# A change to a kernel

A Trainium2 kernel in raw Bass. Each change is traced through the code before it is run; then its result is given, and at the end why.

## The inputs

From the reference program:

~~~python
D_MODEL = 1024
BATCH = 1
SEQ = 1024
DEPTH = 1
HEAD_DIM = 64
Q_BLOCK = 128
CONV_WIDTH = 3
CONV_CH = 256
DSA_HEADS = 4
IDX_HEADS = 4
IDX_DIM = 64
DSA_TOPK_MAX = 256
FOX_HEADS = 4
SWA_HEADS = 4
SWA_KV_HEADS = 2
WINDOW = 128
N_BRANCH = 4
BRANCH_WIDTH = 256
D_FF = -(-8 * D_MODEL // (3 * 256)) * 256
RMS_EPS = 1e-6
N_MOD = 6
IN_SIZES = (
    CONV_CH, CONV_CH, CONV_CH,
    DSA_HEADS * HEAD_DIM, HEAD_DIM, HEAD_DIM,
    IDX_HEADS * IDX_DIM, IDX_DIM, IDX_HEADS,
    FOX_HEADS * HEAD_DIM, FOX_HEADS * HEAD_DIM, FOX_HEADS * HEAD_DIM, FOX_HEADS,
    SWA_HEADS * HEAD_DIM, SWA_KV_HEADS * HEAD_DIM, SWA_KV_HEADS * HEAD_DIM,
    N_BRANCH * D_MODEL,
)
IN_WIDTH = sum(IN_SIZES)
kernel_name = "hybrid_gated_parallel_mixers"
_drawn_inputs = setup_inputs
def setup_inputs(seed: int = 0) -> dict:
    key = jax.random.key(seed)
    ks = jax.random.split(key, 16)
    nrm = lambda k, shape, s: jax.random.normal(k, shape, jnp.float32) * s
    return {
        "x": nrm(ks[0], (BATCH, SEQ, D_MODEL), 1.0),
        "c": nrm(ks[1], (BATCH, D_MODEL), 1.0),
        "w_ada": nrm(ks[2], (DEPTH, D_MODEL, N_MOD * D_MODEL), 0.5 * D_MODEL ** -0.5),
        "b_ada": nrm(ks[3], (DEPTH, N_MOD * D_MODEL), 0.02),
        "norm_g": 1.0 + nrm(ks[4], (DEPTH, 4, D_MODEL), 0.05),
        "w_in": nrm(ks[5], (DEPTH, D_MODEL, IN_WIDTH), D_MODEL ** -0.5),
        "conv_w": nrm(ks[6], (DEPTH, CONV_WIDTH, CONV_CH), CONV_WIDTH ** -0.5),
        "fox_bias": 2.0 + nrm(ks[7], (DEPTH, FOX_HEADS), 0.5),
        "swa_sinks": nrm(ks[8], (DEPTH, SWA_HEADS), 0.5),
        "w_branch": nrm(ks[9], (DEPTH, N_BRANCH, BRANCH_WIDTH, D_MODEL), BRANCH_WIDTH ** -0.5),
        "w_o": nrm(ks[10], (DEPTH, D_MODEL, D_MODEL), D_MODEL ** -0.5),
        "w_gate": nrm(ks[11], (DEPTH, D_MODEL, D_FF), D_MODEL ** -0.5),
        "w_up": nrm(ks[12], (DEPTH, D_MODEL, D_FF), D_MODEL ** -0.5),
        "w_down": nrm(ks[13], (DEPTH, D_FF, D_MODEL), D_FF ** -0.5),
    }
def setup_inputs(seed=0):
    import zlib
    import numpy as np
    out = dict(_drawn_inputs(seed))
    spreads = {}
    factors = {'fox_bias': 2.905, 'swa_sinks': 8.0}
    for name, (base, spread) in spreads.items():
        noise = np.random.default_rng([zlib.crc32(name.encode()), seed]).standard_normal(out[name].shape)
        drawn = base * np.exp(spread * noise) if base else spread * noise
        out[name] = __import__('jax').numpy.asarray(drawn.astype(out[name].dtype))
    for name, factor in factors.items():
        out[name] = (out[name] * factor).astype(out[name].dtype)
    return out
~~~

## The kernel

This version passes the check below. Parts that the changes do not touch are left out, as marked.

~~~python
from contextlib import ExitStack, contextmanager
import concourse.bass as bass
from concourse import mybir
F32 = mybir.dt.float32
F32R = mybir.dt.float32r
BF16 = mybir.dt.bfloat16
ALU = mybir.AluOpType
ACT = mybir.ActivationFunctionType
P = 128
D = 1024
L = 1024
KT = D // P
TT = L // P
HALF = 512
HD = 64
HEADS = 4
BW = 256
BT = BW // P
# ... lines 19 to 29 left out
VN = 456
T_IDX, T_CONV, T_FOX, T_SWA, T_AFS = 0, 3, 9, 13, 16
# ... lines 32 to 35 left out
GT = (KT + BT) * P
PIECES = (0, 3, 1, 5, 2, 4)
SLOTS = 6
OPERANDS, STEPS = 18, 14
STEP_BANK = (0, 1, 0, 1, 2, 3, 1)
STEP_NEW = (True, True, False, False, True, True, True)
WO_BANK = (0, 2, 4, 6, 2, 0, 4, 6)
NORM_BANK = (0, 4, 6, 2, 0, 2, 4, 6)
WO_TOGETHER = 3
FFN_FIRST = (0, 1, 3, 5, 2, 4)
ADA_LATE = [(chunk, k) for k in range(KT) for chunk in (2, 3, 4)] + [(2, KT)] + [(5, k) for k in range(KT + 1)]
ADA_G1, ADA_ALL = 2 * KT + 3 * KT + 1, 2 * KT + 4 * KT + 2
ADA_CUT = (0, 4, 8, 12, 16, 20, 25, 29, 34)
# ... lines 49 to 54 stand in the diff
    def mark(self, ins):
        ins.then_inc(self.sem, 1)
        self.k += 1
    def wait(self):
        self.eng.wait_ge(self.sem, self.base + self.k)
    def then_wait(self, ins):
        self.mark(ins)
        self.wait()
# ... lines 63 to 70 left out
def build(nc, x, w_z, w_v, w_gates, w_o, w_ffn, w_ada, cols, rows, per_head, consts, window_bias, distance, out):
    with ExitStack() as ctx:
        def sb(name, shape, dt=F32):
            return ctx.enter_context(nc.sbuf_tensor(name, shape, dt))
        def sem(name):
            return ctx.enter_context(nc.semaphore(name))
# ... lines 77 to 82 left out
        raw = sb("raw", [P, 2, GT])
# ... lines 84 to 86 left out
        region_b = sb("region_b", [P, 8 * L])
        region_c_at = nc.sbuf_base
        region_c = sb("region_c", [P, 2 * L])
# ... lines 90 to 96 left out
        silu_c = sb("silu_c", [P, KT])
        mod_col = sb("mod_col", [P, 4, KT])
# ... lines 99 to 104 left out
        neg = sb("neg", [P, 2, 4])
# ... lines 106 to 115 left out
        h_f = nc.alloc_sbuf_tensor_at("h_f", [P, 2, KT, L], F32, offset=h_t_at)
        w_f = nc.alloc_sbuf_tensor_at("w_f", [P, 4 * GT], F32, offset=w_t_at)
        y_f = nc.alloc_sbuf_tensor_at("y_f", [P, 2, 2, BT, L], F32, offset=y_t_at)
        ya_back = nc.alloc_sbuf_tensor_at("ya_back", [P, BT, L], F32, offset=y_t_at + BT * L * 4)
        ps = ctx.enter_context(nc.psum_tensor("ps", [P, 8, HALF], F32))
        ya_dram = nc.dram_tensor("ya_dram", (P, BT, L), F32, kind="Internal").ap()
        key_dram = nc.dram_tensor("key_dram", (HD, 2, L), F32, kind="Internal").ap()
        mix_dram = nc.dram_tensor("mix_dram", (P, KT, L), F32, kind="Internal").ap()
        x1_dram = nc.dram_tensor("x1_dram", (P, TT, D), F32, kind="Internal").ap()
        ident, tri, upper, ones, minus = (const[:, i, :] for i in range(5))
        c_col, g0_col, g2_col = col_pack[:, 0:8], col_pack[:, 8:16], col_pack[:, 16:24]
        bias_col = [col_pack[:, 24 + 8 * i:32 + 8 * i] for i in range(4)]
        conv_w = col_pack[:, 56:62].rearrange("p (c k) -> p c k", c=2)
        fox_b, sinks = head_pack[:, 0:4], head_pack[:, 4:8]
        h_hi, h_lo = h_t[:, 0], h_t[:, 1]
# ... lines 131 to 135 left out
        conv_z = region_a[:, 4 * L:4 * L + L + 2]
        vn = region_b[:, 0:TT * VN].rearrange("p (t n) -> p t n", t=TT)
        sc_at, at = {}, TT * VN
        for b in range(KB0, TT):
            sc_at[b] = region_b[:, at:at + (b + 1) * P]
# ... lines 141 to 151 stand in the diff
        sig = region_d[:, 0:HALF]
        prj = region_d[:, HALF:L]
# ... lines 154 to 156 left out
        def y_lo(buf):
            return y_t[:, buf, 1]
# ... lines 159 to 165 stand in the diff
                  T_IDX + 1: ("q", (ys[2], ys[3]), (lo_c[1], lo_c[1])),
                  T_IDX + 2: ("keys of two", (ys[4], ys[6]), (ys[5], ys[7])),
# ... lines 168 to 178 left out
        waste = w_t[:, :, :, D:GT]
        w_flat = w_t[:, :, :, :].rearrange("p a b n -> p (a b n)")
        slot_of = [w_flat[:, n * L:(n + 1) * L] for n in range(SLOTS - 1)] + [slot_c[:, :]]
        slot_hi, slot_lo = [s[:, 0:HALF] for s in slot_of], [s[:, HALF:L] for s in slot_of]
        slot_f = [w_f[:, n * L + HALF:(n + 1) * L] for n in range(SLOTS - 1)] + [region_c[:, HALF:L]]
# ... lines 184 to 198 left out
        def quarter(a, f, half):
            return a[:, f, half * HALF:(half + 1) * HALF]
        LATE = ((0, 0), (1, 0), (1, 1), (0, 1))
        PAIR = ((0, 1), (2, 0))
        def operand(n):
            if n >= 14:
                return raw_at[1 + (n - 14) % 2][:, (n - 14) // 2 * HALF:(n - 14) // 2 * HALF + HALF]
# ... lines 206 to 209 left out
            src = raw_at[b if s in (4, 5) else a]
            return src[:, HALF:L] if s in (2, 4, 6) else src[:, 0:HALF]
        def count(i, per, k, ahead=0):
            return i * per + (per * (ahead - 1) + k)
# ... lines 214 to 219 stand in the diff
        s_rows = sem("s_rows")
        s_xt = [sem(f"s_xt{t}") for t in range(TT)]
# ... lines 222 to 228 stand in the diff
        s_vw_lo = [sem("s_vw_lo0"), sem("s_vw_lo1")]
        s_silu = sem("s_silu")
        s_mod = sem("s_mod")
        s_root = sem("s_root")
        s_norm = sem("s_norm")
        s_ht = sem("s_ht")
        s_hval = sem("s_hval")
        s_hval_act = sem("s_hval_act")
        pool_order = sem("pool_order")
        s_h_hi = sem("s_h_hi")
        s_h = sem("s_h")
        s_v = sem("s_v")
# ... lines 241 to 352 left out
        def stack_parts(T):
            _, hi, lo = stacks[T]
            return list(zip(rows_of, hi, lo))
# ... lines 356 to 362 left out
        def width(T):
            return GT if gate_tiles(T) else D
        branch_buf = {"A": 0, "F": 1, "S": 0, "D": 1}
# ... lines 366 to 368 left out
        def _(sp):
            sp.dma_start(col_pack[:, :], cols).then_inc(s_pack, 16)
            sp.dma_start(head_pack[:, :], per_head).then_inc(s_pack, 16)
# ... lines 372 to 378 stand in the diff
                if T >= 2:
                    sp.wait_ge(s_w_lo, T - 1 + i * step)
# ... lines 381 to 395 stand in the diff
                    sp.wait_ge(s_z_lo, lo_halves(T_CONV))
                    for i, place in enumerate((stacks[T_IDX + 2][1][1], stacks[T_IDX + 2][2][1])):
# ... lines 398 to 426 left out
                sp.dma_start(z[:, dt], mix_dram[:, dt, :]).then_inc(s_refill[dt >= 4], 16)
            for row in range(2):
# ... lines 429 to 440 stand in the diff
            for j, m in enumerate(FFN_FIRST):
                if j == 4:
# ... lines 443 to 479 left out
        def _(pe):
# ... lines 481 to 484 left out
            def tile_half(o, slot, half, k0=0, n=KT, m_hi=h_hi, m_lo=h_lo, read=None, between=None):
                for k in range(n):
                    w = slice((k0 + k) * P, (k0 + k + 1) * P)
                    c = slice(half * HALF, (half + 1) * HALF)
                    mm = product(o, w_t[:, slot, 0, w], w_t[:, slot, 1, w], m_hi[:, k, c], m_lo[:, k, c],
                                 k == 0, k == n - 1)
                    if read is not None:
                        mm.then_inc(read, 1)
                    if between is not None:
                        between(k)
                return mm
# ... lines 496 to 502 stand in the diff
                mm.then_inc(s_ht, 1)
            def norm_x1(t):
                pe.wait_ge(s_norm, TT + t + 1)
                for k in range(KT):
                    mm = pe.matmul(ps[:, NORM_BANK[t] + k // 4, (k % 4) * P:(k % 4 + 1) * P],
# ... lines 508 to 543 stand in the diff
                    pe.wait_ge(s_z_lo, lo_halves(T - 1) + half + 1)
                tile_half(ps[:, half, :], T % 2, half).then_inc(s_z, 1)
# ... lines 546 to 549 left out
            def wo_part(t, half, k):
                hi, lo = wo_at[k]
                tok, c = slice(t * P, (t + 1) * P), slice(half * HALF, (half + 1) * HALF)
                mm = product(ps[:, WO_BANK[t] + half, :], h_hi[:, k, tok], h_lo[:, k, tok], hi[:, c], lo[:, c],
                             k == 0, k == KT - 1)
                if k == KT - 1:
                    mm.then_inc(s_z, 1)
            def wo_tokens(t):
                for half in range(2):
# ... lines 559 to 573 stand in the diff
                for r, b, h in score_units(n):
                    if r == 0:
                        pe.wait_ge(s_z_lo, lo_halves(T_CONV))
# ... lines 577 to 582 stand in the diff
                        c1 = min(c0 + HALF, (b + 1) * P)
                        mm = stack_product(logits_ps(r)[:, c0:c1], T_IDX + h // 2, idx_keys, h,
                                           slice(b * P, (b + 1) * P), slice(c0, c1))
                    mm.then_inc(s_s, 1)
            r = HEADS * (TT - KB0)
            def forget_sums(h0):
                for j in range(2):
# ... lines 590 to 592 left out
                    for c in range(2):
                        mm = pe.matmul(ps[:, 4 + 2 * j + c, :], minus, lg[j][:, c * HALF:(c + 1) * HALF],
                                       start=True, stop=True)
                    mm.then_inc(s_fp, 1)
            def logits(u):
# ... lines 598 to 602 left out
                if kind == "swa":
                    for hh in range(HEADS):
                        pp = slice((hh // 2) * HD, (hh // 2 + 1) * HD)
                        c0 = 0 if b else P
                        mm = pe.matmul(o[:, hh * 2 * P + c0:(hh + 1) * 2 * P], z[pp, hh % 2, q],
# ... lines 608 to 623 left out
                mm.then_inc(s_logit, 1)
# ... lines 625 to 754 left out
            def row_sums(j):
                for c in range(2):
                    mm = pe.matmul(ps[:, 4 + 2 * j + c, :], ones, ada_sum2[:, 3 * j, c * HALF:(c + 1) * HALF],
                                   start=True, stop=True)
                mm.then_inc(s_row_sums, 1)
            pe.wait_ge(s_ada_used, ADA_G1)
            row_sums(0)
            def column_sums(k):
                for c in range(2):
                    mm = pe.matmul(ps[:, 7, c * KT + k:c * KT + k + 1], ada_sum2[:, 1 + c, k * P:(k + 1) * P],
                                   ones[:, 0:1], start=True, stop=True)
                if k == KT - 1:
                    mm.then_inc(s_mod, 1)
            gate_tile(T_WO - 1, 1, read=s_h_read, between=column_sums)
            for k in range(KT):
# ... lines 770 to 779 left out
                else:
                    for t in range(WO_TOGETHER):
                        for half in range(2):
# ... lines 783 to 792 stand in the diff
            wo_tokens(4)
            pe.wait_ge(s_x1, 3)
# ... lines 795 to 811 left out
            def first_half(j, half):
# ... lines 813 to 820 left out
                for k in range(KT):
                    w = slice(k * P, (k + 1) * P)
                    mm = product(ps[:, 2 * up + n % 2, :], hi[:, w], lo[:, w], h_hi[:, k, c], h_lo[:, k, c],
                                 k == 0, k == KT - 1)
                mm.then_inc(s_z, 1)
            def down_product(bank, t, c):
# ... lines 827 to 831 left out
                mm.then_inc(s_y, 1)
# ... lines 833 to 890 left out
            pe.wait_ge(s_h, 4 * TT)
# ... lines 892 to 899 left out
        def _(act):
            order = Order(act, act_order)
            def split_hi(T, i=0, step=0, n=None):
                act.wait_ge(s_raw[T % 2], 16 * (T // 2 + 1) + i * (8 * step))
                if T >= 2:
                    act.wait_ge(s_z, 2 * (T - 1) + i * (2 * step))
                n = n or width(T)
                act.activation(w_t[:, T % 2, 0, 0:n], raw[:, T % 2, 0:n], ACT.Copy).then_inc(s_w_hi, 1)
            def z_half(T, half):
# ... lines 909 to 911 left out
                if T in stacks:
                    c = slice(half * HALF, (half + 1) * HALF)
# ... lines 914 to 917 left out
                    for rows_, dst, _ in stack_parts(T):
                        ins = act.activation(dst[rows_, c], ps[rows_, half, :], ACT.Copy, scale=stack_scale(T))
                    ins.then_inc(s_zf, 1)
# ... lines 921 to 925 left out
                dst, scale = z_dest(T, half)
                act.activation(dst, ps[:, half, :], ACT.Copy, scale=scale).then_inc(s_zf, 1)
            def z_group(T0, n):
                for T in range(T0, T0 + n):
                    z_half(T, 0)
# ... lines 931 to 943 stand in the diff
                return ps[:, b:b + 2, :].rearrange("p a n -> p (a n)")
            def roots(c0, c1, s):
                act.activation(root[:, c0:c1], stat[:, c0:c1], ACT.Sqrt, scale=1.0 / D,
                               bias=eps[:, 0:1]).then_inc(s, 1)
# ... lines 948 to 956 stand in the diff
                roots(t, t + 1, s_root)
            def v_out(t):
                act.wait_ge(s_v, t + 1)
# ... lines 960 to 977 stand in the diff
            order.then_wait(act.activation(lf[:, 1, :], lf[:, 1, :], ACT.Exp, scale=-1.0))
            act.activation(lf[:, 1, :], lf[:, 1, :], ACT.Ln, bias=ones[:, 0:1]).then_inc(s_fln, 1)
            z_group(T_IDX, T_CONV - T_IDX)
# ... lines 981 to 989 left out
            def group_hi(u):
# ... lines 991 to 994 left out
                dst, src = group_turned(u, y_hi(1))
                act.activation(dst, src, ACT.Copy).then_inc(s_o_hi, 1)
# ... lines 997 to 1059 left out
            def mix_hi(dt):
                act.wait_ge(s_mix, MIX0 + 6 * KT + 2 * (dt + 1))
                act.wait_ge(s_h_read, dt + 1)
                act.activation(h_hi[:, dt], z[:, dt], ACT.Copy).then_inc(s_mix_hi, 1)
# ... lines 1064 to 1070 left out
            act.activation(y_hi(0), y_s, ACT.Copy).then_inc(s_ys_hi, 1)
# ... lines 1072 to 1091 left out
            def first_split(j):
# ... lines 1093 to 1096 left out
                dst = w_t[:, T % 2, 0, 0:D] if j < 2 else wide_a[:, 2 * (j - 2)]
                act.activation(dst, raw[:, T % 2, 0:D], ACT.Copy).then_inc(s_w_hi, 1)
# ... lines 1099 to 1102 left out
                square_sum(o_banks(t).rearrange("p a (b n) -> p a b n", b=2), TT + t, waste)
                roots(TT + t, TT + t + 1, s_oroot)
            def x1_root(t):
# ... lines 1106 to 1121 stand in the diff
            for t in range(1, WO_TOGETHER):
                o_root(t)
# ... lines 1124 to 1148 left out
            def slot_split(i, n, ahead=0):
# ... lines 1150 to 1158 left out
                act.activation(slot_hi[n % SLOTS], operand(n), ACT.Copy).then_inc(s_slot_hi, 1)
            def first_term(i, g):
                act.wait_ge(s_step, count(i, STEPS, 7 * g + 1))
                act.activation(quarter(act_lo if g else act_hi, 1, 0), ps[:, 4 * g, :], ACT.Copy).then_inc(s_first, 1)
# ... lines 1163 to 1220 left out
            def t_hi(T):
                act.wait_ge(s_t_sum[T], 1)
                act.activation(t_of[T][0], t_f_of[T][1], ACT.Copy).then_inc(s_t_hi[T], 1)
# ... lines 1224 to 1249 left out
        def _(pool):
            order = Order(pool, pool_order)
            pool.memset(eps[:, :], EPS).then_inc(s_mix, 1)
            def split_lo(T, i=0, step=0, n=None):
                n = n or width(T)
                pool.wait_ge(s_w_hi, T + 1 + i * step)
                pool.tensor_tensor(w_t[:, T % 2, 1, 0:n], raw[:, T % 2, 0:n],
                                   w_t[:, T % 2, 0, 0:n].bitcast(F32), ALU.subtract).then_inc(s_w_lo, 1)
            def h_lo_part(v):
                pool.wait_ge(s_h_hi, v + 1)
                t, kh = (v // 2) % TT, v % 2
# ... lines 1261 to 1275 stand in the diff
                    pool.wait_ge(s_zf, 2 * T + 2)
                    moves = [(hi[i], hi[i], i) for i in range(2)]
# ... lines 1278 to 1280 left out
                for dst, src, i in moves:
                    pool.dma_start(dst[rows_of[1 - i]], src[rows_of[i]]).then_inc(s_moved[T], 16)
# ... lines 1283 to 1300 left out
            def gate_tile(T, dt, first, i=0):
                for half in range(2):
# ... lines 1303 to 1305 left out
                    if first:
                        pool.tensor_tensor(mix, sig, prj, ALU.mult).then_inc(s_mix, 1)
                    else:
                        order.then_wait(pool.tensor_tensor(sig, sig, prj, ALU.mult))
                        pool.tensor_tensor(mix, mix, sig, ALU.add).then_inc(s_mix, 1)
# ... lines 1311 to 1431 left out
            def first_a_lo(n):
                c = slice(n // 2 * HALF, (n // 2 + 1) * HALF)
                pool.wait_ge(s_a_hi, n + 1)
                pool.tensor_tensor(y_lo(0)[:, n % 2, c], act2[n % 2], y_hi(0)[:, n % 2, c].bitcast(F32),
                                   ALU.subtract).then_inc(s_a_lo, 1)
            for n in range(3):
                first_a_lo(n)
            for n in range(14, 18):
                c, f = (n - 14) // 2, n % 2
                pool.wait_ge(s_slot_hi, n - 13)
                pool.tensor_tensor(slot_lo[n % SLOTS], raw[:, (T_FFN + 4 + f) % 2, c * HALF:(c + 1) * HALF],
                                   slot_hi[n % SLOTS].bitcast(F32), ALU.subtract).then_inc(s_slot_lo, 1)
# ... lines 1444 to 1450 left out
            for t in range(TT - 1):
                pool.wait_ge(s_y_norm, t + 1)
                pool.tensor_tensor(x1[:, t], x1[:, t], z[:, t], ALU.add).then_inc(s_final, 1)
        @block.vector
        def _(dve):
            order = Order(dve, dve_order)
# ... lines 1457 to 1486 stand in the diff
                    dve.wait_ge(s_ht, TT + t - 1)
                dve.tensor_scalar(diag[:, t % 2, :], ident, rstd[:, col:col + 1], None, ALU.mult) \
# ... lines 1489 to 1516 stand in the diff
            dve.scalar_tensor_tensor(lf[:, 1, :], lf[:, 0, :], -1.0, lf[:, 0, :], ALU.mult, ALU.max) \
               .then_inc(s_fabs, 1)
            dve.wait_ge(s_fln, 1)
            order.then_wait(dve.scalar_tensor_tensor(lf[:, 2, :], lf[:, 0, :], 0.0, lf[:, 1, :], ALU.min,
                                                     ALU.subtract))
            def stack_lo_half(T, half):
                c = slice(half * HALF, (half + 1) * HALF)
# ... lines 1524 to 1526 left out
                for rows_, hi, lo in stack_parts(T):
                    ins = dve.scalar_tensor_tensor(lo[rows_, c], ps[rows_, half, :], stack_scale(T),
                                                   hi[rows_, c].bitcast(F32), ALU.mult, ALU.subtract)
                ins.then_inc(s_z_lo, 1)
# ... lines 1531 to 1535 left out
            def top_k(blocks, n):
                order.wait()
# ... lines 1538 to 1549 left out
            for b in range(KB0, TT):
                n = (b + 1) * P
                for h in range(HEADS):
# ... lines 1553 to 1559 left out
                    ins.then_inc(s_score, 1)
# ... lines 1561 to 1637 left out
            def biased(u):
# ... lines 1639 to 1664 left out
                dve.tensor_scalar(neg[:, s, 0:1], mx[:, s, 0:1], -1.0, None, ALU.mult).then_inc(s_neg, 1)
# ... lines 1666 to 1700 left out
            for b in range(KB0, TT):
                order.mark(dve.tensor_scalar(sc_at[b], sc_at[b], TAKEN / 2, -BIG, ALU.is_gt, ALU.mult))
            for T in range(T_DSA, T_GD):
                stack_lo(T)
            order.wait()
            dve.wait_ge(s_table, 32)
            dve.wait_ge(s_spill, 16 * (KT - 1))
            attention(U_DSA, HEADS * TT)
            for late, (chunk, k) in enumerate(ADA_LATE):
                ada(2 * KT + late, k, ada_sum2[:, chunk - 2])
            dve.wait_ge(s_rows, 32)
            def g_rows(j):
                dve.wait_ge(s_row_sums, j + 1)
# ... lines 1714 to 1720 stand in the diff
                dve.tensor_tensor(h_lo[:, dt], z[:, dt], h_hi[:, dt].bitcast(F32), ALU.subtract).then_inc(s_mix_lo, 1)
            g_rows(1)
            dve.wait_ge(s_g_row, 2)
            def residual(t):
# ... lines 1725 to 1727 left out
                order.then_wait(dve.reciprocal(rstd[:, c:c + 1], root[:, c:c + 1]))
                order.then_wait(dve.scalar_tensor_tensor(o, o, rstd[:, c:c + 1], g_row[0], ALU.mult, ALU.mult))
                dve.tensor_tensor(x1[:, t], o, x1[:, t], ALU.add).then_inc(s_x1, 1)
            def second_norm(t):
                dve.wait_ge(s_root, TT + t + 1)
                c = 2 * TT + t
                order.then_wait(dve.reciprocal(rstd[:, c:c + 1], root[:, c:c + 1]))
# ... lines 1735 to 1747 left out
            def first_product(n):
                dve.wait_ge(s_silu2, n + 1)
                dve.wait_ge(s_z, 2 * T_FFN + 2 * n + 2)
                dve.tensor_tensor(act2[n % 2], ps[:, 2 + n % 2, :], act2[n % 2], ALU.mult).then_inc(s_a, 1)
            def t_sum(T):
                o_hi, o_lo = t_f_of[T]
                if T == 3:
                    (p_hi, p_lo), (q_hi, q_lo) = b22_f, b12_f
                    order.mark(dve.tensor_tensor(o_lo, p_lo, q_lo, ALU.subtract))
                    order.then_wait(dve.tensor_tensor(o_hi, p_hi, q_hi, ALU.subtract))
                    other = o_hi
                elif T == 2:
                    dve.wait_ge(s_t_sum[3], 1)
                    (p_hi, other), before = b11_f, t3_f[1]
                    order.then_wait(dve.tensor_tensor(o_lo, before, p_hi, ALU.add))
# ... lines 1763 to 1895 left out
    x, c, w_ada, b_ada, norm_g, w_in, conv_w, fox_bias, swa_sinks, w_branch, w_o, w_gate, w_up, w_down = (
        np.asarray(a) for a in (x, c, w_ada, b_ada, norm_g, w_in, conv_w, fox_bias, swa_sinks, w_branch, w_o,
                                w_gate, w_up, w_down))
    w_in, w_ada, b_ada, norm_g = w_in[0], w_ada[0], b_ada[0], norm_g[0]
# ... lines 1900 to 1902 left out
    a_u, a_b, a_c, d_q, d_k, d_v, d_qi, d_ki, d_wi, f_q, f_k, f_v, f_f, s_q, s_k, s_v, g = at
# ... lines 1904 to 1932 left out
    bias = b_ada.reshape(6, D)
# ... lines 1934 to 1952 left out
~~~

## The check

Each version is built for the chip and then run in the instruction-level simulator with its race detector on. The run must end, and the outputs must be finite and agree with the reference within bounds. A version can fail by a data race, a semaphore race, a deadlock, NaN or inf, wrong values, a read of memory that it has not written, or a refusal by the build. The simulator fills memory that was never written with NaN and refuses most reads of bytes that still belong to an earlier tile. The race detector takes semaphore waits and drains, with what follows from them, as order. Queue order serves between TensorE's matmuls and transposes, except in the row-tile case below; on another engine it does not order a compute instruction's write after an earlier compute instruction's read, whatever the distance. It also counts as data races, when nothing orders them, two engines on one PSUM bank and 32-partition quadrant, reads included; two matmuls from different row tiles of one tiling mode into one bank and quadrant; and two Pool instructions in which different Q7 cores both read or both write the same 16 partitions, the cores being counted from each operand's start partition. A wait on an engine's compute instruction covers its earlier compute instructions. Most reads of SBUF or PSUM bytes last written under another tensor's name are refused, padding included.

## Change 1, to the kernel above

~~~diff
--- before.py
+++ after.py
@@ -49,6 +49,7 @@
 U_FOX, U_SWA, U_DSA = 0, HEADS * TT, HEADS * TT + TT
 O_FOX, O_SWA, O_DSA = 0, 2 * TT, 3 * TT
 MIX0 = 1
+UNSHIFTED = 6
 class Order:
     def __init__(self, eng, sem):
         self.eng, self.sem, self.base, self.k = eng, sem, 0, 0
@@ -141,11 +142,15 @@
             at += (b + 1) * P
         y_tok = [region_b[:, at:at + BW], diag[:, :, :].rearrange("p a n -> p (a n)")]
         raw_v = region_b[:, TT * VN:TT * VN + KT * VN]
+        shift_early = [w_f[:, k * D:(k + 1) * D] for k in range(5)] + [raw[:, 0, 0:D], raw[:, 1, 0:D],
+                                                                        region_b[:, 2 * D:3 * D]]
         ada_raw = [region_b[:, i * D:(i + 1) * D] for i in range(3)]
         ada_sum2 = region_b[:, TT * VN:TT * VN + 4 * D].rearrange("p (c n) -> p c n", c=4)
         x1 = region_b[:, :].rearrange("p (t n) -> p t n", t=8)
         ada_sum1 = region_c[:, :].rearrange("p (c n) -> p c n", c=2)
         forget = ada_sum1
+        shift_wide = region_c[:, 0:L].rearrange("p (k n) -> p k n", k=KT)
+        h_again = [region_c[:, L + i * HALF:L + (i + 1) * HALF] for i in range(2)]
         y_s = region_c[:, :].rearrange("p (c n) -> p c n", c=BT)
         g_row = [region_c[:, 0:L], region_c[:, L:2 * L]]
         h_tmp = region_d[:, :]
@@ -159,7 +164,7 @@
         vw = y_t[:, :, :, :, :].rearrange("p a b c n -> p (a b c n)")
         vw_hi_flat, vw_lo_flat = vw[:, 0:KT * VN], vw[:, 4 * L:4 * L + KT * VN]
         vw_hi, vw_lo = (v.rearrange("p (k n) -> p k n", k=KT) for v in (vw_hi_flat, vw_lo_flat))
-        vw_half = [slice(i * KT // 2 * VN, (i + 1) * KT // 2 * VN) for i in range(2)]
+        vw_part = [slice(2 * i * VN, 2 * (i + 1) * VN) for i in range(4)]
         ys = [vw[:, i * L:(i + 1) * L] for i in range(8)]
         lo_c, lo_d = [region_c[:, i * L:(i + 1) * L] for i in range(2)], region_d[:, :]
         stacks = {T_IDX: ("q", (ys[0], ys[1]), (lo_c[0], lo_c[0])),
@@ -214,6 +219,8 @@
         def made(i, n, ahead=0):
             return count(i, OPERANDS, 4 + n + 1, ahead)
         rows_of = [slice(0, HD), slice(HD, P)]
+        def again(n):
+            return n % KT, slice(0, HALF) if n < KT else slice(HALF, UNSHIFTED * P)
         def lo_halves(T):
             return 2 * sum(t < T for t in stack_order)
         s_pack = sem("s_pack")
@@ -222,7 +229,15 @@
         s_ada = [sem(f"s_ada{i}") for i in range(3)]
         s_ada_used = sem("s_ada_used")
         s_raw = [sem("s_raw0"), sem("s_raw1")]
-        s_rawv = [sem("s_rawv0"), sem("s_rawv1")]
+        s_rawv = [sem(f"s_rawv{i}") for i in range(4)]
+        s_scale_in = [sem(f"s_scale_in{k}") for k in range(KT)]
+        s_shift_in = [sem(f"s_shift_in{k}") for k in range(KT)]
+        s_shift_wide = sem("s_shift_wide")
+        s_value_row = sem("s_value_row")
+        s_values = sem("s_values")
+        s_again_sum = sem("s_again_sum")
+        s_again_hi = sem("s_again_hi")
+        s_again = sem("s_again")
         s_w_hi = sem("s_w_hi")
         s_w_lo = sem("s_w_lo")
         s_vw_hi = sem("s_vw_hi")
@@ -372,7 +387,7 @@
             sp.dma_start(const[:, :, :], consts).then_inc(s_pack, 16)
             def ada_load(n, chunk, k):
                 if n >= 3:
-                    sp.wait_ge(s_ada_used, n - 2)
+                    sp.wait_ge(s_ada_used, 2 * KT + n - 2)
                 src = w_ada[chunk, k] if k < KT else rows[chunk // 3:chunk // 3 + 1, :].partition_broadcast(P)
                 sp.dma_start(ada_raw[n % 3], src).then_inc(s_ada[n % 3], 16)
             def tile_load(T, src, i=0, step=0):
@@ -381,15 +396,19 @@
                 sp.dma_start(raw[:, T % 2, 0:src.shape[-1]], src).then_inc(s_raw[T % 2], 16)
             def x_load(t):
                 sp.dma_start(xs[:, t], x[t * P:(t + 1) * P, :]).then_inc(s_xt[t], 16)
-            for chunk in range(2):
-                for k in range(KT):
-                    ada_load(chunk * KT + k, chunk, k)
             x_load(0)
+            for k in range(KT):
+                sp.dma_start(h_f[:, 0, k], w_ada[1, k]).then_inc(s_scale_in[k], 16)
             x_load(1)
-            for part, s in zip(vw_half, s_rawv):
+            for part, s in zip(vw_part, s_rawv):
                 sp.dma_start(raw_v[:, part], w_v[:, part]).then_inc(s, 16)
-            for t in range(2, TT):
+            x_load(2)
+            x_load(3)
+            for k in range(KT):
+                sp.dma_start(shift_early[k], w_ada[0, k]).then_inc(s_shift_in[k], 16)
+            for t in range(4, TT):
                 x_load(t)
+            sp.wait_ge(s_ada_used, 2 * KT - 1)
             for T in range(T_AFS):
                 tile_load(T, w_z[T])
                 if T == T_CONV + 2:
@@ -429,12 +448,12 @@
                 sp.dma_start(g_row[row], rows[2 + row:3 + row, :].partition_broadcast(P)).then_inc(s_rows, 16)
             for k in range(KT):
                 for late in range(ADA_CUT[k], ADA_CUT[k + 1]):
-                    ada_load(2 * KT + late, *ADA_LATE[late])
+                    ada_load(late, *ADA_LATE[late])
                 T = T_GD + 2 + k
                 tile_load(T, w_gates[3 * KT + T - T_GD] if T < T_WO else w_o[T - T_WO])
             for T in range(T_WO + 2, T_FFN):
                 tile_load(T, w_o[T - T_WO])
-            sp.wait_ge(s_mod, 4)
+            sp.wait_ge(s_mod, 6)
             sp.wait_ge(s_g_row, 2)
             for t in range(TT):
                 sp.dma_start(x1[:, t], x[t * P:(t + 1) * P, :]).then_inc(s_xt[t], 16)
@@ -496,7 +515,8 @@
             def turn_x(t):
                 pe.wait_ge(s_norm, t + 1)
                 if t >= 2:
-                    pe.wait_ge(s_hval, 2 * (t - 1))
+                    pe.wait_ge(s_hval, t - 1)
+                    pe.wait_ge(s_hval_act, t - 1)
                 for k in range(KT):
                     mm = pe.transpose(ps[:, 2 * (t % 2) + k // 4, (k % 4) * P:(k % 4 + 1) * P],
                                       xs[:, t, k * P:(k + 1) * P], ident)
@@ -508,36 +528,47 @@
                                    x1[:, t, k * P:(k + 1) * P], diag[:, t % 2, :], start=True, stop=True)
                 mm.then_inc(s_ht, 1)
             pe.wait_ge(s_pack, 48)
-            for c in range(2):
-                pe.wait_ge(s_ada_used, (c + 1) * KT)
+            def modulation(c, bank):
                 for k in range(KT):
-                    mm = pe.matmul(ps[:, 5, c * KT + k:c * KT + k + 1], ada_sum1[:, c, k * P:(k + 1) * P],
-                                   ones[:, 0:1], start=True, stop=True)
-            mm.then_inc(s_mod, 1)
+                    mm = pe.matmul(ps[:, bank, k:k + 1], ada_sum1[:, c, k * P:(k + 1) * P], ones[:, 0:1],
+                                   start=True, stop=True)
+                mm.then_inc(s_mod, 1)
             def token_major(t):
-                pe.wait_ge(s_h, 2 * (t + 1))
+                pe.wait_ge(s_h, 2 * t + (1 if t == 0 else 2))
                 if t >= 2:
                     pe.wait_ge(s_vn, t - 1)
                 c = slice(t * P, (t + 1) * P)
                 for k in range(KT):
                     if t == 0 and k == KT // 2:
-                        pe.wait_ge(s_vw_lo[1], 1)
+                        pe.wait_ge(s_h, 2)
+                    if t == 0 and k % 2 == 0:
+                        pe.wait_ge(s_vw_lo[k // 4], k // 2 % 2 + 1)
                     mm = product(ps[:, 4 + t % 2, 0:VN], h_hi[:, k, c], h_lo[:, k, c], vw_hi[:, k, :],
                                  vw_lo[:, k, :], k == 0, k == KT - 1)
                 mm.then_inc(s_v, 1)
-            for t in range(2):
-                turn_x(t)
-            pe.wait_ge(s_vw_lo[0], 1)
+            turn_x(0)
+            pe.wait_ge(s_ada_used, KT)
+            modulation(1, 5)
+            turn_x(1)
             pe.wait_ge(s_mod, 2)
-            for t in range(2, TT):
-                turn_x(t)
-                token_major(t - 2)
-            token_major(TT - 2)
-            token_major(TT - 1)
+            for t in range(TT):
+                token_major(t)
+                if t + 2 < TT:
+                    turn_x(t + 2)
+                if t + 3 == TT:
+                    pe.wait_ge(s_ada_used, 2 * KT)
+                    modulation(0, 6)
+            pe.wait_ge(s_shift_wide, 1)
+            for k in range(KT):
+                mm = pe.matmul(ps[:, 7, 0:VN], shift_wide[:, k], raw_v[:, k * VN:(k + 1) * VN], start=k == 0,
+                               stop=k == KT - 1)
+            mm.then_inc(s_value_row, 1)
             def z_half(T, half):
                 e = 2 * T + half
                 if half == 0:
                     pe.wait_ge(s_w_lo, T + 1)
+                if T == T_IDX:
+                    pe.wait_ge(s_again, KT * (half + 1))
                 if e >= 2:
                     pe.wait_ge(s_zf, e - 1)
                 if T - 1 in stacks:
@@ -559,15 +590,16 @@
                     for k in range(KT):
                         wo_part(t, half, k)
             def second_values_read(t):
-                pe.wait_ge(s_hval, 2 * TT + t + 1)
-                pe.wait_ge(s_hval_act, t + 1)
+                pe.wait_ge(s_hval, TT + t + 1)
+                pe.wait_ge(s_hval_act, TT + t + 1)
             def stack_product(o, Tq, keys_of, head, q, k):
                 i = head % 2
                 keys, keys_lo = keys_of
                 queries = stacks[Tq][1][i]
                 pe.matmul(o, queries[:, q], keys[i][:, k], start=True, stop=False)
                 return pe.matmul(o, queries[:, q], keys_lo[i][:, k], start=False, stop=True)
-            pe.wait_ge(s_hval, 2 * TT)
+            pe.wait_ge(s_hval, TT)
+            pe.wait_ge(s_hval_act, TT)
             z_group(T_IDX, T_CONV - T_IDX)
             for n in range(2 * (T_FOX - T_CONV)):
                 z_half(T_CONV + n // 2, n % 2)
@@ -577,6 +609,7 @@
                         for T in range(T_IDX, T_CONV):
                             pe.wait_ge(s_moved[T], 32)
                         pe.wait_ge(s_vn, TT)
+                        pe.wait_ge(s_values, 1)
                     if r >= 2:
                         pe.wait_ge(s_relu, r - 1)
                     for c0 in range(0, (b + 1) * P, HALF):
@@ -783,10 +816,10 @@
                             wo_part(t, half, k)
                 if k == KT // 2:
                     pe.wait_ge(s_ada_used, ADA_ALL)
-                    pe.wait_ge(s_mod, 4)
+                    pe.wait_ge(s_mod, 6)
                     row_sums(1)
             pe.wait_ge(s_g_row, 2)
-            pe.wait_ge(s_mod, 4)
+            pe.wait_ge(s_mod, 6)
             wo_tokens(3)
             norm_x1(0)
             pe.wait_ge(s_x1, 2)
@@ -931,13 +964,19 @@
                     z_half(T, 1)
             def h_hi_part(v):
                 t, kh = (v // 2) % TT, v % 2
-                if v < 2 * TT:
-                    act.wait_ge(s_hval, v + 1)
-                else:
-                    act.wait_ge(s_hval_act if kh else s_hval, t + 1 + (0 if kh else 2 * TT))
+                act.wait_ge(s_hval_act if kh else s_hval, v // 2 + 1)
                 act.activation(h_hi[:, 4 * kh:4 * kh + 4, t * P:(t + 1) * P],
                                h_tmp[:, kh * HALF:(kh + 1) * HALF].rearrange("p (k n) -> p k n", k=4),
                                ACT.Copy).then_inc(s_h_hi, 1)
+            def h_values(count, bank, i):
+                act.wait_ge(s_ht, count + 1)
+                if count:
+                    act.wait_ge(s_h, 2 * count)
+                for kk in range(KT // 2, KT):
+                    ins = act.activation(h_tmp[:, kk * P:(kk + 1) * P],
+                                         ps[:, bank, (kk - KT // 2) * P:(kk - KT // 2 + 1) * P], ACT.Identity,
+                                         scale=mod_col[:, i + 1, kk:kk + 1], bias=mod_col[:, i, kk:kk + 1])
+                ins.then_inc(s_hval_act, 1)
             def square_sum(src, col, squares):
                 order.then_wait(act.activation(squares, src, ACT.Square, accum_out=stat[:, col:col + 1]))
             def banks(b):
@@ -948,9 +987,9 @@
             act.wait_ge(s_pack, 48)
             act.activation(silu_c[:, :], c_col, ACT.Silu).then_inc(s_silu, 1)
             act.wait_ge(s_mix, MIX0)
-            def vw_hi_half(i):
+            def vw_hi_part(i):
                 act.wait_ge(s_rawv[i], 16)
-                act.activation(vw_hi_flat[:, vw_half[i]], raw_v[:, vw_half[i]], ACT.Copy).then_inc(s_vw_hi, 1)
+                act.activation(vw_hi_flat[:, vw_part[i]], raw_v[:, vw_part[i]], ACT.Copy).then_inc(s_vw_hi, 1)
             def x_root(t):
                 act.wait_ge(s_xt[t], 16)
                 square_sum(xs[:, t], t, banks(6))
@@ -960,18 +999,27 @@
                 act.activation(vn[:, t, :], ps[:, 4 + t % 2, 0:VN], ACT.Copy).then_inc(s_vn, 1)
             x_root(0)
             x_root(1)
-            vw_hi_half(0)
-            vw_hi_half(1)
-            x_root(2)
-            for t in range(1, TT + 1):
-                h_hi_part(2 * (t - 1))
-                h_hi_part(2 * (t - 1) + 1)
-                if t + 2 < TT:
-                    x_root(t + 2)
-                if t == 3:
-                    split_hi(0)
-                if t >= 3:
-                    v_out(t - 3)
+            vw_hi_part(0)
+            vw_hi_part(1)
+            for t in range(TT):
+                act.wait_ge(s_mod, 4 if t >= UNSHIFTED else 2)
+                h_values(t, 2 * (t % 2) + 1, 0)
+                h_hi_part(2 * t)
+                h_hi_part(2 * t + 1)
+                if t == 0:
+                    vw_hi_part(2)
+                    vw_hi_part(3)
+                    x_root(2)
+                if t + 3 < TT:
+                    x_root(t + 3)
+                if t >= 2:
+                    v_out(t - 2)
+            split_hi(0)
+            for n in range(2 * KT):
+                k, c = again(n)
+                act.wait_ge(s_v, UNSHIFTED)
+                act.wait_ge(s_again_sum, n + 1)
+                act.activation(h_hi[:, k, c], h_again[n % 2][:, 0:c.stop - c.start], ACT.Copy).then_inc(s_again_hi, 1)
             v_out(TT - 2)
             v_out(TT - 1)
             act.wait_ge(s_fabs, 1)
@@ -1106,16 +1154,8 @@
                 act.wait_ge(s_x1, t + 1)
                 square_sum(x1[:, t].rearrange("p (a b n) -> p a b n", a=2, b=2), 2 * TT + t, waste)
                 roots(2 * TT + t, 2 * TT + t + 1, s_root)
-            def h_values(t):
-                act.wait_ge(s_ht, TT + t + 1)
-                act.wait_ge(s_h, 2 * (TT + t))
-                for kk in range(KT // 2, KT):
-                    ins = act.activation(h_tmp[:, kk * P:(kk + 1) * P],
-                                         ps[:, NORM_BANK[t] + 1, (kk - KT // 2) * P:(kk - KT // 2 + 1) * P],
-                                         ACT.Identity, scale=mod_col[:, 3, kk:kk + 1], bias=mod_col[:, 2, kk:kk + 1])
-                ins.then_inc(s_hval_act, 1)
             def second_h(t):
-                h_values(t)
+                h_values(TT + t, NORM_BANK[t] + 1, 2)
                 h_hi_part(2 * (TT + t))
                 h_hi_part(2 * (TT + t) + 1)
             o_root(0)
@@ -1261,15 +1301,21 @@
                 at = (slice(None), slice(4 * kh, 4 * kh + 4), slice(t * P, (t + 1) * P))
                 pool.tensor_tensor(h_lo[at], h_tmp[:, kh * HALF:(kh + 1) * HALF].rearrange("p (k n) -> p k n", k=4),
                                    h_hi[at].bitcast(F32), ALU.subtract).then_inc(s_h, 1)
-            part = vw_half[0]
-            pool.wait_ge(s_vw_hi, 1)
-            pool.tensor_tensor(vw_lo_flat[:, part], raw_v[:, part], vw_hi_flat[:, part].bitcast(F32),
-                               ALU.subtract).then_inc(s_vw_lo[0], 1)
             for t in range(TT):
                 h_lo_part(2 * t)
                 h_lo_part(2 * t + 1)
-                if t == 2:
-                    split_lo(0)
+                if t == 0:
+                    for i in (2, 3):
+                        part = vw_part[i]
+                        pool.wait_ge(s_vw_hi, i + 1)
+                        pool.tensor_tensor(vw_lo_flat[:, part], raw_v[:, part], vw_hi_flat[:, part].bitcast(F32),
+                                           ALU.subtract).then_inc(s_vw_lo[1], 1)
+            split_lo(0)
+            for n in range(2 * KT):
+                k, c = again(n)
+                pool.wait_ge(s_again_hi, n + 1)
+                pool.tensor_tensor(h_lo[:, k, c], h_again[n % 2][:, 0:c.stop - c.start], h_hi[:, k, c].bitcast(F32),
+                                   ALU.subtract).then_inc(s_again, 1)
             def stack_moves(T):
                 kind, hi, lo = stacks[T]
                 if kind == "k":
@@ -1457,30 +1503,50 @@
             dve.wait_ge(s_pack, 48)
             dve.tensor_copy(ident_b[:, :], ident)
             order.mark(dve.tensor_copy(tri_b[:, :], tri))
-            def ada(n, k, dst):
-                dve.wait_ge(s_ada[n % 3], 16 * (n // 3 + 1))
-                src, s = ada_raw[n % 3], silu_c[:, k:k + 1] if k < KT else 1.0 / P
+            def weighted(dst, src, k):
+                s = silu_c[:, k:k + 1] if k < KT else 1.0 / P
                 if k == 0:
-                    ins = dve.tensor_scalar(dst, src, s, None, ALU.mult)
-                else:
-                    dve.wait_ge(s_ada_used, n - (2 if 2 * KT <= n < ADA_G1 else 0))
-                    ins = dve.scalar_tensor_tensor(dst, src, s, dst, ALU.mult, ALU.add)
-                ins.then_inc(s_ada_used, 1)
+                    return dve.tensor_scalar(dst, src, s, None, ALU.mult)
+                return dve.scalar_tensor_tensor(dst, src, s, dst, ALU.mult, ALU.add)
+            def ada(late, k, dst):
+                n = 2 * KT + late
+                dve.wait_ge(s_ada[late % 3], 16 * (late // 3 + 1))
+                if k:
+                    dve.wait_ge(s_ada_used, n - (2 if n < ADA_G1 else 0))
+                weighted(dst, ada_raw[late % 3], k).then_inc(s_ada_used, 1)
+            def scale_sum(k):
+                dve.wait_ge(s_scale_in[k], 16)
+                if k:
+                    dve.wait_ge(s_ada_used, k)
+                weighted(ada_sum1[:, 1], h_f[:, 0, k], k).then_inc(s_ada_used, 1)
+            def shift_sum(k):
+                dve.wait_ge(s_shift_in[k], 16)
+                if k:
+                    dve.wait_ge(s_ada_used, KT + k)
+                weighted(ada_sum1[:, 0], shift_early[k], k).then_inc(s_ada_used, 1)
             def normed_x(t):
                 dve.wait_ge(s_root, t + 1)
                 order.then_wait(dve.reciprocal(rstd[:, t:t + 1], root[:, t:t + 1]))
                 dve.tensor_scalar(xs[:, t], xs[:, t], rstd[:, t:t + 1], None, ALU.mult).then_inc(s_norm, 1)
             dve.wait_ge(s_silu, 1)
-            for chunk in range(2):
-                for k in range(KT):
-                    ada(chunk * KT + k, k, ada_sum1[:, chunk])
-            normed_x(0)
+            order.mark(dve.memset(mod_col[:, 0, :], 0.0))
+            for k in range(KT):
+                scale_sum(k)
+                if k == 2:
+                    normed_x(0)
+            normed_x(1)
+            for i in range(2):
+                part = vw_part[i]
+                dve.wait_ge(s_vw_hi, i + 1)
+                dve.tensor_tensor(vw_lo_flat[:, part], raw_v[:, part], vw_hi_flat[:, part].bitcast(F32),
+                                  ALU.subtract).then_inc(s_vw_lo[0], 1)
             def mod_columns(at, i, g):
                 dve.tensor_tensor(mod_col[:, i, :], at[:, 0:KT], bias_col[i], ALU.add)
                 order.then_wait(dve.tensor_tensor(mod_col[:, i + 1, :], at[:, KT:2 * KT], bias_col[i + 1], ALU.add))
                 return dve.scalar_tensor_tensor(mod_col[:, i + 1, :], mod_col[:, i + 1, :], 1.0, g, ALU.add, ALU.mult)
             dve.wait_ge(s_mod, 1)
-            mod_columns(ps[:, 5, :], 0, g0_col).then_inc(s_mod, 1)
+            order.then_wait(dve.tensor_tensor(mod_col[:, 1, :], ps[:, 5, 0:KT], bias_col[1], ALU.add))
+            dve.scalar_tensor_tensor(mod_col[:, 1, :], mod_col[:, 1, :], 1.0, g0_col, ALU.add, ALU.mult).then_inc(s_mod, 1)
             dve.wait_ge(s_mod, 2)
             def make_diag(t, col):
                 if t >= 2:
@@ -1489,28 +1555,45 @@
                    .then_inc(s_norm, 1)
             def h_values(count, i):
                 dve.wait_ge(s_ht, count + 1)
-                for kh in range(2 if count < TT else 1):
-                    v = 2 * count + kh
-                    if v >= 2:
-                        dve.wait_ge(s_h, v - 1)
-                    bank = (2 * (count % 2) if count < TT else NORM_BANK[count - TT]) + kh
-                    for k in range(4):
-                        kk = 4 * kh + k
-                        ins = dve.tensor_scalar(h_tmp[:, kk * P:(kk + 1) * P], ps[:, bank, k * P:(k + 1) * P],
-                                                mod_col[:, i + 1, kk:kk + 1], mod_col[:, i, kk:kk + 1],
-                                                ALU.mult, ALU.add)
-                    ins.then_inc(s_hval, 1)
-            normed_x(1)
-            for t in range(TT):
+                if count:
+                    dve.wait_ge(s_h, 2 * count - 1)
+                bank = 2 * (count % 2) if count < TT else NORM_BANK[count - TT]
+                for kk in range(KT // 2):
+                    ins = dve.tensor_scalar(h_tmp[:, kk * P:(kk + 1) * P], ps[:, bank, kk * P:(kk + 1) * P],
+                                            mod_col[:, i + 1, kk:kk + 1], mod_col[:, i, kk:kk + 1],
+                                            ALU.mult, ALU.add)
+                ins.then_inc(s_hval, 1)
+            shift_done = 0
+            for t in range(UNSHIFTED):
                 h_values(t, 0)
-                if t == 0:
-                    part = vw_half[1]
-                    dve.wait_ge(s_vw_hi, 2)
-                    dve.tensor_tensor(vw_lo_flat[:, part], raw_v[:, part], vw_hi_flat[:, part].bitcast(F32),
-                                      ALU.subtract).then_inc(s_vw_lo[1], 1)
                 if t + 2 < TT:
                     normed_x(t + 2)
+                for k in range(shift_done, min(KT, 2 * t)):
+                    shift_sum(k)
+                shift_done = min(KT, 2 * t)
+            dve.wait_ge(s_mod, 3)
+            dve.wait_ge(s_hval_act, UNSHIFTED)
+            dve.wait_ge(s_hval, UNSHIFTED)
+            dve.tensor_tensor(mod_col[:, 0, :], ps[:, 6, 0:KT], bias_col[0], ALU.add).then_inc(s_mod, 1)
+            dve.wait_ge(s_mod, 4)
+            for t in range(UNSHIFTED, TT):
+                h_values(t, 0)
+            dve.tensor_copy(shift_wide, mod_col[:, 0, :].unsqueeze(2).broadcast_to((P, KT, P))).then_inc(s_shift_wide, 1)
+            dve.wait_ge(s_h, 2 * UNSHIFTED)
+            for n in range(2 * KT):
+                k, c = again(n)
+                if n >= 2:
+                    dve.wait_ge(s_again, n - 1)
+                dve.scalar_tensor_tensor(h_again[n % 2][:, 0:c.stop - c.start], h_hi[:, k, c].bitcast(F32),
+                                         mod_col[:, 0, k:k + 1], h_lo[:, k, c].bitcast(F32), ALU.add,
+                                         ALU.add).then_inc(s_again_sum, 1)
             dve.wait_ge(s_vn, TT)
+            dve.wait_ge(s_value_row, 1)
+            for t in range(UNSHIFTED):
+                ins = dve.tensor_tensor(vn[:, t], ps[:, 7, 0:VN], vn[:, t], ALU.add)
+                order.mark(ins)
+            order.wait()
+            dve.tensor_copy(neg[:, 0, 0:1], vn[:, 0, 0:1]).then_inc(s_values, 1)
             f3, fa, fe = (lf[:, i, :].rearrange("p (t h) -> p t h", t=TT) for i in (0, 1, 2))
             order.then_wait(dve.tensor_tensor(f3, vn[:, :, VFF:VFF + HEADS],
                                               fox_b.unsqueeze(1).broadcast_to((P, TT, HEADS)), ALU.add))
@@ -1714,7 +1797,7 @@
                 sums = ps[:, 4 + 2 * j:6 + 2 * j, :].rearrange("p a n -> p (a n)")
                 dve.tensor_tensor(g_row[j], sums, g_row[j], ALU.mult).then_inc(s_g_row, 1)
             g_rows(0)
-            dve.wait_ge(s_mod, 3)
+            dve.wait_ge(s_mod, 5)
             mod_columns(ps[:, 7, :], 2, g2_col).then_inc(s_mod, 1)
             for dt in range(KT):
                 dve.wait_ge(s_mix_hi, dt + 1)
~~~

### Trace

1. Hunks in order.
- Constant `UNSHIFTED = 6`.
- New views: `shift_early` (five of `w_f`, two of `raw`, one of `region_b`), and `shift_wide` and `h_again` in `region_c`.
- `vw_half` becomes `vw_part`, four slices. New helper `again(n)`. About 24 new semaphores.
- SP: scale chunk goes to `h_f[:, 0, k]`, shift chunk to `shift_early`; late `ada_load` is renumbered from 0.
- SP and PE wait `s_mod` 6 where they waited 4.
- PE: `turn_x` waits change; `modulation(c, bank)` uses banks 5 and 6; the token loop is reordered; a value-row product goes to bank 7; new waits on `s_again` and `s_values`.
- ACT: takes the upper half of `h_values`; vw parts and the again loop follow.
- Pool: vw parts 2 and 3, `split_lo(0)` moved, again loop.
- DVE: scale and shift sums, zero shift for tiles 0 to 5, shift repair of h and of vn.

2. Do the early loads land in free bytes? `GT` is 1280, so `w_f` holds 5120 columns, exactly five of 1024. `raw` gives two. `region_b[:, 2048:3072]` overlaps vn rows 4 to 6 (vn row t starts at 456t) but not `raw_v`, which starts at 3648. vn row 4 is written by `v_out(4)`, in ACT's trip t=6, behind `act.wait_ge(s_mod, 4)`. That value follows DVE's wait for 3, which follows PE's wait for `s_ada_used` 16, so shift 7 has been read.

3. Is `raw` or `w_t` overwritten too soon? `tile_load(0)` is behind `sp.wait_ge(s_ada_used, 2 * KT - 1)`, which is 15: eight scale sums and shifts 0 to 6. Shifts 0 to 4 read `w_f`, 5 and 6 read `raw`. `split_hi(0)` waits on that load, so its writes to `w_t` follow too. Shift 7 is outside both. Names: each load is read by DVE under the name that wrote it, and `w_t` bytes are rewritten under `w_t` before PE reads them. The order holds.

4. `h_f[:, 0, k]` covers h_hi. The first h_hi write is ACT's `h_hi_part(0)`, after `s_mod` 2, after all scale sums. `xs` is defined in left-out lines, but the earlier version wrote h_hi for tile 0 while later x tiles were live, so x cannot share those bytes.

5. Sums. `scale_sum(k)` waits `s_ada_used` k and `shift_sum(k)` waits KT + k, so every in-place add sees its predecessor. DVE trips: t=1 takes shifts 0,1; t=2: 2,3; t=3: 4,5; t=4: 6,7; t=5 none. That gives 16. Late n=0 increments to 17; `ada_load(3)` waits 16+1=17, the use of slot 0. `s_ada[late % 3]` now counts late loads only. `ADA_G1` stays 41 and `ADA_ALL` 50.

6. `s_mod`: modulation(1) gives 1, DVE 2, modulation(0) 3, DVE 4, `column_sums` 5, `mod_columns` 6. Each producer waits on the preceding value or on something behind it. The consumers at 2, 3, 4, 5 and 6 agree.

7. PSUM. Does modulation(0) in bank 6 meet `square_sum(..., banks(6))`? It runs after `turn_x(7)`, which needs `s_norm` 8, hence `normed_x(7)`, hence `x_root(7)` finished. Bank 7's value row is later still. Bank 5's scale columns are read before `s_mod` 2, which PE awaits before `token_major`. ACT reads bank 2(t%2)+1 and DVE bank 2(t%2), apart. `turn_x(t)` waits both value counts at t-1, the readers of tile t-2.

8. Could the loop stall? Trip 0: DVE `normed_x(2)` needs `x_root(2)`, after ACT's `h_hi_part(0)`, which needs `s_hval` 1, already incremented. PE `token_major(0)` needs `s_h` 1 and then 2, and `s_vw_lo[0]` 1,2 from DVE, `s_vw_lo[1]` 1,2 from Pool: k=0,2,4,6 give exactly these. Trip 5: `token_major(5)` needs `s_h` 12 and `s_vn` 4; `v_out(3)` is in ACT trip 5, behind no unmet wait. `turn_x(7)` needs `x_root(7)`, done in ACT trip 4. ACT trip 6 waits `s_mod` 4; DVE needs 3, from PE after trip 5. `token_major(7)` needs `s_vn` 6 from `v_out(5)` in trip 7. No circular wait.

9. h_tmp: DVE rewrites the lower half after `s_h` 2·count−1, ACT the upper after 2·count. Pool's subtraction of that half follows ACT's copy, so both readers are covered. For the second norm, counts are TT+t+1 on both value semaphores, as `h_hi_part`'s v//2+1 gives.

10. Zero shift: the memset of `mod_col[:, 0]` precedes `s_mod` 2. It is overwritten after `s_hval_act` 6 and `s_hval` 6, so every reader of zero has finished; tiles 6 and 7 wait for 4.

11. The again loop. n=0: DVE waits `s_h` 12, reads h_hi and h_lo columns 0:512 of k=0, and writes `h_again[0]`, whose old content (scale sums) PE read before `s_mod` 1. ACT waits `s_v` 6 and `s_again_sum` 1 before overwriting h_hi, so tokens 0 to 5 have been multiplied. Pool waits `s_again_hi` 1, then writes h_lo. n=2 waits `s_again` 1, freeing buffer 0. n=8: columns 512:768, width 256. n=15 ends with `s_again` 16. PE's first z half waits 8 and the second 16, matching columns. Tiles 6,7 at columns 768: are untouched. Does the loop block on ACT's `v_out(6)`? That is after the loop; DVE waits `s_vn` 8 only after its own.

12. `shift_wide` overwrites the shift sums, read by PE before `s_mod` 3. The product uses the same shift in all 128 stationary columns, so bank 7 holds shift·w_v on every partition, 456 columns in one bank; the operands are fp32 SBUF. `raw_v` is still live: scores in those bytes come from DVE after `s_value_row`. `lo_c[0]` is overwritten by DVE later, likewise after that wait; `lo_c[1]` (h_again's bytes) after `s_again` 16 through PE's second T_IDX half.

13. vn rows 0 to 5 gain the bank 7 row: one PSUM input and one SBUF input, legal on VectorE. The Trainium skill's Vector engine page says a same-engine read after a write needs a semaphore; each add is marked and `order.wait()` precedes the copy and `f3`. PE waits `s_values` before its first scores, so matmuls on vn and anything waiting on scores come later. `neg` is a dummy target; later writes to it follow many waits on DVE.

14. Arithmetic: vn is a plain copy of a linear product, so adding the row equals multiplying shifted h. h becomes (hi+shift)+lo, split anew; only fp32 rounding differs, though top-k is sensitive to it.

15. Semaphores: the SKILL page gives 256; 24 more cannot be totalled from the printed lines.

16. Weighing: no order or count failed. The riskiest new access is ACT's overwrite of h_hi in place, closed by `act.wait_ge(s_v, UNSHIFTED)` with `s_again_sum`. Residual doubt is unseen readers of vn and the semaphore total. The forecast is a pass.

Verdict before the run: it passes the check (chance of passing: 82 in 100).

### Result

The version deadlocked.

~~~text
DeadlockException: Deadlock detected!
simulate(): machine quiescent with 9 timeline(s) still parked — deadlock:
  Core 0: SP waits for DVE, DVE waits for SP.
  The program has branches, so an instruction said to be still to come may never run.
  Core 0: SP is stuck at I-213 (DMACopy, kernel.py:392): s_ada_used (Sem113) is 16 and must be >= 17. DVE I-9411 (TensorScalarPtr, kernel.py:1509) would add 1, but DVE is stuck at it; 33 more instructions would add to it.
  Core 0: DVE is stuck at I-9411 (TensorScalarPtr, kernel.py:1509): s_ada1 (Sem111) is 16 and must be >= 96. SP I-217 (DMACopy, kernel.py:392) would add 16, but comes 2 instructions after I-213, where SP is stuck; 9 more instructions would add to it.
  Core 0: PE is stuck at I-10082 (FusedRegOps, just before kernel.py:501): s_w_lo (Sem143) is 44 and must be >= 45. PL I-7766 (TensorTensor, kernel.py:1296) would add 1, but PL is stuck at it; 15 more instructions would add to it.
  Core 0: ACT is stuck at I-6805 (EventSemaphore, just before kernel.py:940): s_raw0 (Sem114) is 352 and must be >= 368. SP I-215 (DMACopy, kernel.py:396) would add 16, but comes 1 instruction after I-213, where SP is stuck; 9 more instructions would add to it.
  Core 0: PL is stuck at I-7766 (TensorTensor, kernel.py:1296): s_w_hi (Sem142) is 44 and must be >= 45. ACT I-6806 (Activation, kernel.py:940) woul
~~~

## Trying a fix

DVE waits for `s_ada1` to reach 96 while it holds 16; SP, in `ada_load(3)`, waits for `s_ada_used` to reach 17 while it holds 16. The change made the first parameter of `ada` the late index and adds `2 * KT` inside, but the unprinted-in-the-diff caller still passes `2 * KT + late`. Its first call therefore passes 16: slot 16 % 3 = 1, count 16 * (16 // 3 + 1) = 96. Only `ada_load(1)` has filled slot 1, giving 16; `ada_load(4)` stands behind the stuck `ada_load(3)`, so neither moves. ACT, PE and Pool wait behind the tile load that follows on SP; the message is cut in Pool's line. The caller must pass `late`; changing `ada` back would break the new load numbering. No other printed call has this slip.

~~~diff
--- before.py
+++ after.py
@@ -1791,5 +1791,5 @@
             attention(U_DSA, HEADS * TT)
             for late, (chunk, k) in enumerate(ADA_LATE):
-                ada(2 * KT + late, k, ada_sum2[:, chunk - 2])
+                ada(late, k, ada_sum2[:, chunk - 2])
             dve.wait_ge(s_rows, 32)
             def g_rows(j):
~~~

With `late` 0 the call waits for `s_ada[0]` at 16, which `ada_load(0)` supplies, and raises `s_ada_used` to 17, which frees `ada_load(3)`. The 34 late sums end at 50, equal to `ADA_ALL`, and each sum waits for its predecessor in its own row. No semaphore or byte is added. The remaining risk is a fault that the deadlock hid, such as an unseen reader of `vn` or changed rounding in the top-k choice. Chance of passing: 84 in 100.

The patched version passed the check.

The run confirms the cause and the forecast's pass; the patched version was not run on a chip. The patch cures the fault and takes back no part of the change.

## Why change 1 failed

A semaphore wait can be met only if increments that do not themselves depend on it reach its count, so where a slot is loaded again only after its use, as in `ada_load`, producer and consumer must derive the same slot and count for one load. The code decides this. Before the change, SP and `ada` both took the full index, counted from `2 * KT` for late loads. The Trainium skill's page on debugging hangs lists unsatisfiable semaphore waits as a cause, so a chip would hang too (not run).

The trace in hindsight. Step 5 went wrong. It said "Late n=0 increments to 17" and "`s_ada[late % 3]` now counts late loads only". The second holds for SP's increments, but the step assumed that the argument reaching `late` was the loop's `late`. It never quoted the call.

That call is printed in the kernel, inside `for late, (chunk, k) in enumerate(ADA_LATE)`, and no hunk of the change touches it. Substituting its first argument into the new body would have shown the mismatch; the patched version alters that argument alone and passes.

Step 1 recorded only SP's renumbering, and step 16's "no order or count failed" rests on the error in step 5. The constants 41 and 50 in step 5 recount correctly.

To carry over. When a change moves an offset into a function or renumbers its index, find every call, unchanged ones included, and evaluate the first trip's argument inside the new body against the producer's semaphore count.
